# A change to a kernel

A Trainium2 kernel in raw Bass for eight cores. Each change is traced through the code before it is run; then its result is given, and at the end why.

## The inputs

From the reference program:

~~~python
D_MODEL = 1024
BATCH = 8
SEQ = 2048
DEPTH = 1
DEC_BATCH = 128
DEC_SEQ = 1
PAST_LEN = 16384
PAGE_SIZE = 128
PLE_DIM = 256
D_FF = 2816
CHUNK = 128
A_GROUPS = 4
A_GROUP_DIM = 128
A_WIDTH = A_GROUPS * A_GROUP_DIM
B_HEADS = 4
B_DK = 128
B_DV = 256
B_KW = B_HEADS * B_DK
B_VW = B_HEADS * B_DV
GATE_RANK = 16
GATE_NORM = 16.0
GLA_BLOCK = 32
EPS = 1e-6
IN_SIZES = (A_WIDTH, A_WIDTH, B_KW, B_KW, B_VW, B_VW, GATE_RANK, D_MODEL, D_MODEL)
IN_COLS = sum(IN_SIZES)
IN_SPLITS = tuple(int(s) for s in np.cumsum(IN_SIZES)[:-1])
kernel_name = "hybrid_gmlp_gla_macaron_step"
def setup_inputs(seed: int = 0) -> dict:
    key = jax.random.key(seed)
    ks = iter(jax.random.split(key, 40))
    def nrm(shape, scale):
        return jax.random.normal(next(ks), shape, jnp.float32) * scale
    def gain(shape):
        return 1.0 + nrm(shape, 0.02)
    L = DEPTH
    return {
        "x_prompt": nrm((BATCH, SEQ, D_MODEL), 1.0),
        "x_sample": nrm((DEC_BATCH, DEC_SEQ, D_MODEL), 1.0),
        "p_prompt": nrm((L, BATCH, SEQ, PLE_DIM), 1.0),
        "p_sample": nrm((L, DEC_BATCH, DEC_SEQ, PLE_DIM), 1.0),
        "state_gla": nrm((L, DEC_BATCH, B_HEADS, B_DK, B_DV), 0.1),
        "g_ffn1": gain((L, D_MODEL)),
        "w_ffn1_in": nrm((L, D_MODEL, 2 * D_FF), D_MODEL ** -0.5),
        "w_ffn1_out": nrm((L, D_FF, D_MODEL), D_FF ** -0.5),
        "g_mix": gain((L, D_MODEL)),
        "w_in": nrm((L, D_MODEL, IN_COLS), D_MODEL ** -0.5),
        "ln_v_g": gain((L, A_WIDTH)),
        "ln_v_b": nrm((L, A_WIDTH), 0.02),
        "w_spatial": nrm((L, A_GROUPS, CHUNK, CHUNK), CHUNK ** -0.5),
        "b_spatial": 1.0 + nrm((L, A_GROUPS, CHUNK), 0.02),
        "w_gate_up": nrm((L, GATE_RANK, B_KW), GATE_RANK ** -0.5),
        "b_gate": nrm((L, B_KW), 0.02),
        "g_gla_out": gain((L, B_DV)),
        "w_proj_a": nrm((L, A_WIDTH, D_MODEL), A_WIDTH ** -0.5),
        "w_proj_b": nrm((L, B_VW, D_MODEL), B_VW ** -0.5),
        "w_out": nrm((L, D_MODEL, D_MODEL), D_MODEL ** -0.5),
        "g_ffn2": gain((L, D_MODEL)),
        "w_ffn2_in": nrm((L, D_MODEL, 2 * D_FF), D_MODEL ** -0.5),
        "w_ffn2_out": nrm((L, D_FF, D_MODEL), D_FF ** -0.5),
        "g_ple": gain((L, D_MODEL)),
        "w_ple_gate": nrm((L, D_MODEL, D_MODEL), D_MODEL ** -0.5),
        "w_ple": nrm((L, PLE_DIM, D_MODEL), PLE_DIM ** -0.5),
        "g_final": gain((D_MODEL,)),
    }
~~~

## The kernel

This version passes the check below. Parts that the changes do not touch are left out, as marked.

~~~python
import math
from contextlib import ExitStack
import numpy as np
import concourse.bass as bass
import concourse.mybir as mybir
from concourse.bass_utils import run_bass_kernel_spmd
F32 = mybir.dt.float32
BF16 = mybir.dt.bfloat16
AF = mybir.ActivationFunctionType
ALU = mybir.AluOpType
EPS = 1e-6
NCORES = 8
D = 1024
KC = 8
# ... lines 15 to 18 left out
SLOT = 4096
NSLOT = 6
NT = 2
TCOLS = [912, 1152]
TFIRST = [0, 912]
SEGS = [[(0, 400), (400, 512)], [(0, 384), (384, 384), (768, 384)]]
NBLK = [7, 9]
BLK0 = [NS, 0]
GB0 = [0, 7]
C_GFFN1, C_GMIX, C_GFFN2, C_GPLE, C_GFIN, C_GGLA, NCOLS = 0, 8, 16, 24, 32, 40, 42
class Signal:
    def __init__(self, sem, step, earlier):
        self.sem, self.step, self.earlier = sem, step, earlier
        self.value, self.values = 0, {}
    def inc(self, *key):
        self.value += self.step
        assert key not in self.values, key
        self.values[key] = self.value
        return self.sem, self.step
# ... lines 38 to 44 stand in the diff
        self.bank, self.free = {}, [None] * len(tiles)
    def take(self, *key, free, keep=False):
        i = self.queue.pop(0)
        if not keep:
            self.queue.append(i)
        before, self.free[i] = self.free[i], free
        self.bank[key] = i
        return self.tiles[i], before
    def drop(self, *key):
        self.queue.append(self.bank[key])
# ... lines 55 to 68 stand in the diff
    def view(self, name, kc, ncols):
        s = self.earlier["slot"][name] if self.earlier else 0
        return self.tiles[s][:, 0:kc * ncols].rearrange("p (k n) -> p k n", k=kc)
    def loaded(self, name):
        s = self.earlier["slot"][name] if self.earlier else 0
        return self.loads[s].at(name)
    def used(self, name, key):
        self.last[name] = key
    def last_use(self, name):
        return self.earlier["last"][name] if self.earlier else ("none",)
class Ring:
    def __init__(self, tiles, earlier):
        self.tiles, self.earlier = tiles, earlier
        self.n, self.index, self.free = 0, {}, [None] * len(tiles)
    def take(self, key, free):
        i = self.n % len(self.tiles)
        self.n += 1
        before, self.free[i] = self.free[i], free
        self.index[key] = i
        return self.tiles[i], before
    def __call__(self, *key):
        return self.tiles[self.earlier[key] if self.earlier else 0]
def block_at(t, b):
    col = BLK0[t] + 128 * b
    for si, (c0, n) in enumerate(SEGS[t]):
# ... lines 94 to 103 left out
def last(t):
    return len(SEGS[t]) - 1
def gate_b_segs(t, half):
    order = list(range(len(SEGS[t])))
    return order[::-1] if (t, half) == (0, 0) else order
def ffn_order(f, t, G):
    segs, rows = range(len(SEGS[t])), range(min(4, JH - 4 * G))
    if (f, t, G) == (1, 0, 0):
# ... lines 112 to 118 left out
def build(earlier):
# ... lines 120 to 150 left out
    tables = {}
    with st:
        def sb(name, shape, dt):
            return st.enter_context(nc.sbuf_tensor("s_" + name, list(shape), dt))
        def signal(name, step=1):
            s = Signal(st.enter_context(nc.semaphore(name)), step, earlier["signals"][name] if earlier else None)
            tables.setdefault("signals", {})[name] = s.values
            return s
        def scratch(name, tiles):
            r = Ring(tiles, earlier["rings"][name] if earlier else None)
            tables.setdefault("rings", {})[name] = r.index
            return r
        zone = sb("zone", [128, 21888], F32)
        def zf(off, n):
            assert off % 4 == 0 and off // 4 + n <= 21888
# ... lines 166 to 169 left out
        ring = [sb(f"ring{i}", [128, SLOT], BF16) for i in range(NSLOT)]
# ... lines 171 to 190 left out
        assert CVF + 3072 >= 29184 + JH * 1824
# ... lines 192 to 200 left out
        rinv_t = [sb(f"rinv{i}", [128, 512], F32) for i in range(2)]
# ... lines 202 to 241 left out
        filled = signal("filled")
# ... lines 243 to 278 left out
        pled = signal("pled")
        yd = signal("yd")
        masks = signal("masks")
        slot_loads = [signal(f"slot{i}", 16) for i in range(NSLOT)]
        xl = {(t, si, i): signal(f"xl{t}{si}{i}", 16) for t in range(NT) for si in range(len(SEGS[t])) for i in range(2)}
        pl = signal("pl", 16)
        head = [signal("head0", 16), signal("head1", 16)]
        ccols = signal("ccols", 16)
        const = {n: signal("c_" + n, 16) for n in ("lng", "lnb", "wsf", "bcol", "w00", "brow", "wgu", "bg", "wlr")}
        s0l = [signal(f"s0l{i}", 16) for i in range(4)]
        s0s = [signal(f"s0s{i}", 16) for i in range(4)]
        ys = {(t, si): signal(f"ys{t}{si}", 16) for t in range(NT) for si in range(len(SEGS[t]))}
# ... lines 291 to 297 stand in the diff
        osq_of = scratch("osq", sqb)
        def rinv_tile(norm, t, si):
            if norm == "fin" and t == 0:
                return sqb[si][:].bitcast(F32)
            return rinv_of(norm, t, si)
        xv = xT_d.rearrange("(k p) n -> p k n", p=128)
        pv_ = pT_d.rearrange("(k p) n -> p k n", p=128)
        yv = yT_d.rearrange("(k p) n -> p k n", p=128)
        def wview(w_d, c0, ncols, kc=KC):
            return w_d.rearrange("(k p) n -> p k n", p=128)[:, 0:kc, c0:c0 + ncols]
        def pe_program(pe):
            late = []
            turn = [0]
            def attach(ins, event):
                if event is not None:
                    ins._wait_ge(*event)
            def stat_feed(norm, t, si, c):
                n = SEGS[t][si][1]
                if c == 0:
                    ps, before = bank.take("st", norm, t, si, free=rinvd.at(norm, t, si), keep=True)
                    if before is not None:
                        pe.wait_ge(*before)
                ins = pe.matmul(bank("st", norm, t, si)[:, 0:n], ones_b[:], sq_of(norm, t, si, c)[:, 0:n], start=(c == 0), stop=(c == KC - 1))
                ins._wait_ge(*squared.at(norm, t, si, c))
                ins.then_inc(*summed.inc(norm, t, si, c))
                if c == KC - 1:
                    bank.drop("st", norm, t, si)
            def stat_later(groups, *key):
                late.append((turn[0] + groups, key))
            def tick():
                turn[0] += 1
                while late and late[0][0] <= turn[0]:
                    stat_feed(*late.pop(0)[1])
            def project(key, free, piece, off, rhs, nkc, n, norm=None):
                ps, before = bank.take(*key, free=free)
                if norm is not None and before is not None:
                    pe.wait_ge(*before)
                for k in range(nkc):
                    ins = pe.matmul(ps[:, 0:n], piece[:, k, off:off + 128], rhs[:, k, :], start=(k == 0), stop=(k == nkc - 1))
                    if norm is not None:
# ... lines 338 to 340 left out
                ins.then_inc(*filled.inc(*key))
                tick()
            def ffn(f, t):
                norm = f"f{f}"
                for G in range(6):
                    if G < 5:
                        pg, pu, nj = ("fg", f, t, G), ("fu", f, t, G), 4
                        vg, vu = slots.view(pg, KC, 512), slots.view(pu, KC, 512)
                        if (f, t, G) != (1, 0, 0):
# ... lines 350 to 355 left out
                    for si, jj in ffn_order(f, t, G):
                            n = SEGS[t][si][1]
                            j = 4 * G + jj
                            first = (norm, t, si) if G == 0 and jj == 0 else None
                            if (f, t, G, si, jj) == (1, 0, 0, 0, 0):
                                pe.wait_ge(*head[0].at())
                                pe.wait_ge(*head[1].at())
                            if (f, t, G, si, jj) == (1, 0, 0, 0, 2):
# ... lines 364 to 366 left out
                            if G < 5 and si == 0 and jj == 0 and (f, t, G) != (1, 0, 0):
                                pe.wait_ge(*slots.loaded(pu))
                            project(("u", f, t, j, si), hd.at(f, t, j, si), vu, jj * 128, xn_v[t][si], KC, n)
                    slots.used(pg, ("u", f, t, j, last(t)))
                    slots.used(pu, ("u", f, t, j, last(t)))
                after = "mix" if f == 1 else "ple"
                for half in range(2):
                    for si, (c0, n) in enumerate(SEGS[t]):
                        if half == 0:
                            pe.wait_ge(*hd.at(f, t, JH - 1, si))
                        for c in range(4 * half, 4 * half + 4):
                            key = ("o", f, t, c, si)
                            ps, before = bank.take(*key, free=xadd.at("f", f, t, c, si))
                            for i, (j0, nj) in enumerate(WO_PIECES):
# ... lines 381 to 389 left out
                                slots.used(name, key)
                            ins.then_inc(*filled.inc(*key))
                            stat_later(3 if (c, si) == (KC - 1, last(t)) else 2, after, t, si, c)
# ... lines 393 to 408 left out
            def lowrank(t, si):
                n = SEGS[t][si][1]
                ps, before = bank.take("lr", t, si, free=lr_copied.at(t, si))
                if before is not None:
                    pe.wait_ge(*before)
                for k in range(KC):
                    ins = pe.matmul(ps[0:16, 0:n], wlr[:, k, :], xn_v[t][si][:, k, :], start=(k == 0), stop=(k == KC - 1))
                    ins._wait_ge(*xnd.at("mix", t, si, k))
                ins.then_inc(*filled.inc("lr", t, si))
                tick()
            def logits(t, si, hh):
                c0, n = SEGS[t][si]
                ps, before = bank.take("lg", t, si, hh, free=scand.at(t, si, hh))
                if before is not None:
# ... lines 423 to 432 left out
            def turn_k(t, b):
# ... lines 434 to 436 left out
                if before is not None:
# ... lines 438 to 453 left out
            def block_out(t, b):
# ... lines 455 to 458 left out
                for i in range(2):
                    ps, before = bank.take("ro", t, b, i, free=yod.at(t, b, i), keep=True)
                    if before is not None:
# ... lines 462 to 476 left out
            def block_state(t, b):
                outs = []
                for i in range(2):
                    ps, before = bank.take("sd", t, b, i, free=s_new.at(t, b, 2 * i + 1))
                    if before is not None:
# ... lines 482 to 488 left out
            def epi_sum(t, b):
                w = NS if b == "s" else 128
                ps, before = bank.take("rs", t, b, free=orms.at(t, b, "exp"))
                if before is not None:
# ... lines 493 to 514 left out
            step = [0]
            def sample_step():
                n = step[0]
                step[0] += 1
                if n == 0:
                    ps, before = bank.take("ro", 0, "s", free=yod.at(0, "s"), keep=True)
                    if before is not None:
# ... lines 522 to 524 left out
                if n < NS:
                    outs = []
                    for i in range(2):
                        ps, before = bank.take("so", n, i, free=s0new.at(n, 2 * i + 1))
                        if before is not None:
# ... lines 530 to 548 left out
            def recurrence(t):
# ... lines 550 to 573 left out
                for b in range(NBLK[t]):
                    si = block_at(t, b)[0]
                    phase = seg_blocks(t, si).index(b) if si < last(t) else None
                    block_out(t, b)
                    block_state(t, b)
                    if phase == 0:
                        lowrank(t, si + 1)
                    if phase == 1:
# ... lines 582 to 586 left out
                    if phase == 2:
# ... lines 588 to 594 left out
                    elif b in VA_EARLY[t]:
                        va_block(t, VA_EARLY[t].index(b))
                    if phase == 0:
# ... lines 598 to 609 left out
            def mixer(t):
# ... lines 611 to 655 left out
                if t == 0:
                    ps, before = bank.take("sg", 0, "s", free=mixed.at(0, "s", 3))
                    if before is not None:
# ... lines 659 to 683 left out
                for half in range(2):
# ... lines 685 to 687 left out
                    order = gate_b_segs(t, half)
                    for si in order:
                        c0, n = segs[si]
                        for c in range(4 * half, 4 * half + 4):
# ... lines 692 to 696 left out
                            if si == order[0] and c == 4 * half:
# ... lines 698 to 701 left out
                for si, (c0, n) in enumerate(segs):
                    pe.wait_ge(*mad.at("b", t, KC - 1, si))
                    for c in range(KC):
                        name = ("w", t, "out", c // 4)
                        if si == 0 and c % 4 == 0:
                            pe.wait_ge(*slots.loaded(name))
                        stat_later(3, "f2", t, si, c)
                        project(("mo", t, c, si), xadd.at("m", t, c, si), slots.view(name, KC, 512), c % 4 * 128, ma[t][:, :, c0:c0 + n], KC, n)
                        slots.used(name, ("mo", t, c, si))
            def ple(t):
                pe.wait_ge(*pl.at(t))
                for si, (c0, n) in enumerate(SEGS[t]):
                    for c in range(KC):
                        pg, pp = ("w", t, "pg", c // 4), ("w", t, "pl")
                        if si == 0 and c % 4 == 0:
                            pe.wait_ge(*slots.loaded(pg))
                        first = ("ple", t, si) if c == 0 else None
# ... lines 719 to 741 stand in the diff
                ffn(2, t)
                ple(t)
            while late:
                stat_feed(*late.pop(0)[1])
        def act_program(act):
            def sg_tile(key, free):
                tile, before = sg_of.take(key, free)
                if before is not None:
                    act.wait_ge(*before)
                return tile
            def square(norm, t, si, c):
                n = SEGS[t][si][1]
                tile, before = sq_of.take((norm, t, si, c), summed.at(norm, t, si, c))
                if before is not None:
                    act.wait_ge(*before)
                ins = act.activation(tile[:, 0:n], x_v[t][si][:, c, :], AF.Square, scale=1.0 / 32.0)
                if norm == "f1":
                    ins._wait_ge(*xl[t, si, c // 4].at())
                elif norm == "fin":
                    ins._wait_ge(*pled.at("x", t, c, si))
                elif norm == "f2":
                    ins._wait_ge(*xadd.at("m", t, c, si))
                else:
                    ins._wait_ge(*xadd.at("f", 1 if norm == "mix" else 2, t, c, si))
                ins.then_inc(*squared.inc(norm, t, si, c))
            def prefetch_ln():
                act.activation(dummy[0:1, 0:1], ones_b[0:1, 0:1], AF.Ln)
            def rinv(norm, t, si):
                n = SEGS[t][si][1]
                ps = bank("st", norm, t, si)
                ins = act.activation(ps[:, 0:n], ps[:, 0:n], AF.Ln, bias=EPS)
                ins._wait_ge(*summed.at(norm, t, si, KC - 1))
                ins.then_inc(*lnd.inc(norm, t, si))
                if norm == "fin" and t == 0:
                    tile = rinv_tile(norm, t, si)
                else:
                    tile, before = rinv_of.take((norm, t, si), yd.at(t, si, KC - 1) if norm == "fin" else xnd.at(norm, t, si, KC - 1))
                    if before is not None:
                        act.wait_ge(*before)
                ins = act.activation(tile[:, 0:n], ps[:, 0:n], AF.Exp, scale=-0.5)
                ins._wait_ge(*lnd.at(norm, t, si))
                ins.then_inc(*rinvd.inc(norm, t, si))
            def ffn(f, t):
# ... lines 785 to 792 stand in the diff
                for G in range(6):
                    for si, jj in ffn_order(f, t, G):
                            n = SEGS[t][si][1]
                            j = 4 * G + jj
                            tile = sg_tile(("f", f, t, j, si), hd.at(f, t, j, si))
                            ins = act.activation(tile[:, 0:n], bank("g", f, t, j, si)[:, 0:n], AF.Silu)
                            ins._wait_ge(*filled.at("g", f, t, j, si))
                            ins.then_inc(*gated.inc("f", f, t, j, si))
                prefetch_ln()
                after = "mix" if f == 1 else "ple"
                for half in range(2):
                    for si in range(len(SEGS[t])):
                        for c in range(4 * half, 4 * half + 4):
                            square(after, t, si, c)
                            if half == 1 and c == 4 and si > 0:
                                rinv(after, t, si - 1)
            def gates(kind, t, order, func, free):
                for c, si in order:
                    n = SEGS[t][si][1]
                    tile = sg_tile((kind, t, c, si), free(c, si))
                    key = ("gb", t, c, si) if kind == "gb" else ("gate", kind, t, c, si)
                    ins = act.activation(tile[:, 0:n], bank(*key)[:, 0:n], func)
                    ins._wait_ge(*filled.at(*key))
# ... lines 816 to 823 left out
            def decay_log(t, si, hh):
                n = SEGS[t][si][1]
                ps = bank("lg", t, si, hh)
                ins = act.activation(ps[:, 0:n], ps[:, 0:n], AF.Exp, scale=-1.0)
                ins._wait_ge(*filled.at("lg", t, si, hh))
                ins.then_inc(*decay.inc("e", t, si, hh))
                ins = act.activation(ps[:, 0:n], ps[:, 0:n], AF.Ln, bias=1.0)
                ins._wait_ge(*decay.at("e", t, si, hh))
                ins.then_inc(*decay.inc("lp", t, si, hh))
                if t == 0 and si == 0:
                    ins = act.activation(aTs[:, hh * 16:(hh + 1) * 16], ps[:, 0:NS], AF.Exp, scale=-1.0 / 16.0)
                    ins._wait_ge(*decay.at("lp", t, si, hh))
                    ins.then_inc(*decay.inc("a", hh))
# ... lines 837 to 865 left out
            def epi_squares(t, b):
                w = NS if b == "s" else 128
                tile, before = osq_of.take((t, b), filled.at("rs", t, b))
                if before is not None:
# ... lines 870 to 898 left out
                    ins.then_inc(*(s_cast.inc(gb) if hh == 3 else s_cast.inc(gb, hh)))
            step = [0]
            def sample_step():
                n = step[0]
                step[0] += 1
                if n < NS:
                    if n >= 2:
                        act.wait_ge(*filled.at("ro", 0, "s", n - 2))
                    ins = act.activation(snb[n % 2].rearrange("p h v -> p (h v)"), s0b[n % 4].rearrange("p h v -> p (h v)"), AF.Copy)
                    ins._wait_ge(*s0new.at(n, 3))
                    ins.then_inc(*sn_cast.inc(n))
                if n == NS + 1:
# ... lines 911 to 916 stand in the diff
                decay_exp(t, 0, 0)
# ... lines 918 to 924 stand in the diff
                if t == 0:
                    copy_v(0, "s")
                copy_k(t, 0)
                if t == 0:
                    copy_k(0, "s")
                copy_v(t, 2)
                for b in range(NBLK[t]):
                    si = block_at(t, b)[0]
                    phase = seg_blocks(t, si).index(b) if si < last(t) else None
# ... lines 934 to 949 stand in the diff
                        decay_exp(t, si + 1, 2)
                        decay_exp(t, si + 1, 3)
                    if b + 3 < NBLK[t]:
                        copy_v(t, b + 3)
                    if t == 0:
                        sample_step()
            def mixer(t):
                segs = SEGS[t]
                recurrence(t)
                blocks = ln_blocks(t)
                epi_rms(t, NBLK[t] - 1)
                for i, b in enumerate(blocks):
# ... lines 962 to 992 left out
                order = [(c, si) for half in range(2) for si in gate_b_segs(t, half) for c in range(4 * half, 4 * half + 4)]
                gates("b", t, order, AF.Sigmoid, lambda c, si: mad.at("b", t, c, si))
                prefetch_ln()
                for si in range(len(segs)):
                    for c in range(KC):
                        square("f2", t, si, c)
                        if si > 0 and c == 1:
                            rinv("f2", t, si - 1)
            def ple(t):
                rinv("ple", t, last(t))
                for si, (c0, n) in enumerate(SEGS[t]):
                    for c in range(KC):
                        if si > 0 and c == 2:
                            if t == 0:
                                rinv("f1", 1, 0)
                            rinv("fin", t, si - 1)
                        gates("p", t, [(c, si)], AF.Sigmoid, lambda c, si: pled.at("x", t, c, si))
                        if c > 0:
# ... lines 1011 to 1019 stand in the diff
            act.wait_ge(*init.at("ones_b"))
            prefetch_ln()
            for si in range(len(SEGS[0])):
                for c in range(KC):
                    square("f1", 0, si, c)
                if si < last(0):
                    rinv("f1", 0, si)
            for t in range(NT):
                ffn(1, t)
                mixer(t)
                ffn(2, t)
                ple(t)
            rinv("fin", 1, last(1))
        def dve_program(dve):
            gain = {"f1": C_GFFN1, "mix": C_GMIX, "f2": C_GFFN2, "ple": C_GPLE}
            def normalise(norm, t, si, ks):
                n = SEGS[t][si][1]
                for k in ks:
                    ins = dve.scalar_tensor_tensor(xn_v[t][si][:, k, :], x_v[t][si][:, k, :], cols[:, gain[norm] + k:gain[norm] + k + 1], rinv_tile(norm, t, si)[:, 0:n], ALU.mult, ALU.mult)
                    if k == 0:
                        ins._wait_ge(*rinvd.at(norm, t, si))
                    ins.then_inc(*xnd.inc(norm, t, si, k))
            def scale_y(t, si, ks):
                n = SEGS[t][si][1]
                x = x_v[t][si]
                for k in ks:
                    ins = dve.scalar_tensor_tensor(x[:, k, :], x[:, k, :], cols[:, C_GFIN + k:C_GFIN + k + 1], rinv_tile("fin", t, si)[:, 0:n], ALU.mult, ALU.mult)
                    if k == 0:
                        ins._wait_ge(*rinvd.at("fin", t, si))
                    ins.then_inc(*yd.inc(t, si, k))
            def ffn(f, t):
# ... lines 1051 to 1056 stand in the diff
                for G in range(6):
                    for si, jj in ffn_order(f, t, G):
                            c0, n = SEGS[t][si]
                            j = 4 * G + jj
                            if (f, t, j) == (1, 1, 9) and si == 0:
                                dve.wait_ge(*ys[0, 0].at())
                                dve.wait_ge(*ys[0, 1].at())
                            if (f, t, j) == (2, 0, JH - 1) and si == 0:
                                dve.wait_ge(*cvs.at())
                            dve.wait_ge(*gated.at("f", f, t, j, si))
# ... lines 1067 to 1073 stand in the diff
                                    scale_y(0, y[0], [y[1]])
                                y_left = y_left[2:]
                after = "mix" if f == 1 else "ple"
                for half in range(2):
                    for si, (c0, n) in enumerate(SEGS[t]):
                        for c in range(4 * half, 4 * half + 4):
                            x = x_v[t][si][:, c, :]
                            ins = dve.scalar_tensor_tensor(x, bank("o", f, t, c, si)[:, 0:n], 0.5, x, ALU.mult, ALU.add)
                            ins._wait_ge(*filled.at("o", f, t, c, si))
                            ins.then_inc(*xadd.inc("f", f, t, c, si))
                            if half == 1 and si > 0 and c in (5, 6):
                                normalise(after, t, si - 1, range(4 * (c - 5), 4 * (c - 5) + 4))
# ... lines 1086 to 1094 left out
            def scan(t, si, hh):
                p0, n = prompt_cols(t, si)
                if hh >= 2:
                    dve.wait_ge(*decay.at("al", t, si, hh - 2))
                elif si > 0:
                    dve.wait_ge(*decay.at("al", t, si - 1, hh + 2))
                elif t > 0:
                    dve.wait_ge(*decay.at("al", t - 1, last(t - 1), hh + 2))
                else:
                    dve.wait_ge(*masks.at("WsT"))
                    dve.wait_ge(*init.at("starts1"))
                if t == 0 and si == 0:
                    dve.wait_ge(*decay.at("a", hh))
                ins = dve.tensor_tensor_scan(cum_t[hh % 2][:, 0:n], starts[:, 0:n], bank("lg", t, si, hh)[:, p0:p0 + n], 0.0, ALU.mult, ALU.add)
                ins._wait_ge(*decay.at("lp", t, si, hh))
                ins.then_inc(*scand.inc(t, si, hh))
# ... lines 1111 to 1164 left out
                    ins.then_inc(*yod.inc(t, b, i))
            def make_kmask(n):
                if n >= 2:
                    dve.wait_ge(*filled.at("so", n - 2))
                ins = dve.tensor_scalar(kmask[n % 2][:, :], ks_s[:, :], idsmp[:, n:n + 1], None, ALU.mult)
                ins._wait_ge(*kstd.at(0, "s"))
                ins.then_inc(*kmd.inc(n))
            step = [0]
            def sample_step():
                n = step[0]
                step[0] += 1
                if n >= NS:
# ... lines 1177 to 1183 stand in the diff
                    src = bank("so", n, hh // 2)[:, hh % 2 * 256:hh % 2 * 256 + 256]
                    ins = dve.scalar_tensor_tensor(s0[:, hh, :], s0[:, hh, :], aTs[:, hh * 16 + n:hh * 16 + n + 1], src, ALU.mult, ALU.add)
                    if hh == 0:
                        ins._wait_ge(*filled.at("so", n))
                    ins.then_inc(*s0new.inc(n, hh))
                if n + 1 < NS:
                    make_kmask(n + 1)
            def recurrence(t):
                copy_v(t, 0)
                scan(t, 0, 0)
                scan(t, 0, 1)
                copy_v(t, 1)
                scan(t, 0, 2)
                scan(t, 0, 3)
                if t == 0:
                    copy_v(0, "s")
                for hh in range(4):
                    take_q(t, 0, hh)
                    take_k(t, 0, hh)
                    normalise("mix", t, last(t), range(2 * hh, 2 * hh + 2))
                copy_v(t, 2)
# ... lines 1205 to 1210 stand in the diff
                    update_state(t, b)
                    if phase == 1:
                        scan(t, si + 1, 2)
                        scan(t, si + 1, 3)
                        take_q(t, si + 1, 0)
                        take_k(t, si + 1, 0)
                        take_q(t, si + 1, 1)
                    if phase == 2:
                        take_k(t, si + 1, 1)
                        take_q(t, si + 1, 2)
                        take_k(t, si + 1, 2)
                        take_q(t, si + 1, 3)
# ... lines 1223 to 1233 stand in the diff
                    if t == 0:
                        sample_step()
                epi_norm(t, NBLK[t] - 1)
            def mixer(t):
                segs = SEGS[t]
                blocks = ln_blocks(t)
                recurrence(t)
                if t == 1:
                    for hh in range(4):
                        ins = dve.tensor_scalar(Sf[:, hh, :], Sf[:, hh, :], alast[:, hh, 15:16], None, ALU.mult)
                        if hh == 0:
                            ins._wait_ge(*s_new.at(1, NBLK[1] - 1, 3))
# ... lines 1246 to 1340 left out
                for si, (c0, n) in enumerate(segs):
                    for c in range(KC):
# ... lines 1343 to 1346 left out
                        if si > 0 and 3 <= c < 7:
                            normalise("f2", t, si - 1, range(2 * c - 6, 2 * c - 4))
            def ple(t):
                for si, (c0, n) in enumerate(SEGS[t]):
                    for c in range(KC):
                        if si == 0 and 1 <= c <= 4:
                            normalise("ple", t, last(t), range(2 * c - 2, 2 * c))
# ... lines 1354 to 1362 left out
                        if t == 0 and si > 0 and 3 <= c < 7:
                            normalise("f1", 1, 0, range(2 * c - 6, 2 * c - 4))
# ... lines 1365 to 1386 left out
            scale_y(1, last(1), range(KC))
        def pool_program(pool):
            def room(name):
                tile, landed, before = slots.take(name)
                if before is not None:
                    pool.wait_ge(*filled.at(*slots.last_use(before)))
                return tile, landed
            def load(name, src, kc, ncols):
                tile, landed = room(name)
                view = tile[:, 0:kc * ncols].rearrange("p (k n) -> p k n", k=kc)
                pool.dma_start(out=view, in_=src).then_inc(*landed.inc(name))
            def ffn_group(f, t, G):
                w = w1i_d if f == 1 else w2i_d
                load(("fg", f, t, G), wview(w, G * 512, 512), KC, 512)
                load(("fu", f, t, G), wview(w, DFF + G * 512, 512), KC, 512)
            def first_group():
                pieces = [(("fg", 1, 0, 0), 0), (("fu", 1, 0, 0), DFF)]
                views = []
                for i, (name, c0) in enumerate(pieces):
# ... lines 1406 to 1416 stand in the diff
                tile, landed = room(("fl", f, t))
                view = tile[:].rearrange("p (k n) -> p k n", k=KC)
                pool.dma_start(out=view[:, :, 0:256], in_=wview(w, 2560, 256)).then_inc(*landed.inc("gate half", f, t))
                pool.dma_start(out=view[:, :, 256:512], in_=wview(w, DFF + 2560, 256)).then_inc(*landed.inc(("fl", f, t)))
                for half in range(2):
                    for i, (j0, nj) in enumerate(WO_PIECES):
                        load(("wo", f, t, half, i), wo[:, j0:j0 + nj, half * 512:half * 512 + 512], nj, 512)
            def constants():
                pool.dma_start(out=lng[:], in_=lng_d.partition_broadcast(128)).then_inc(*const["lng"].inc())
                pool.dma_start(out=lnb[:], in_=lnb_d.partition_broadcast(128)).then_inc(*const["lnb"].inc())
                pool.dma_start(out=wsf, in_=wsT_d.rearrange("g s t -> s g t")).then_inc(*const["wsf"].inc())
                pool.dma_start(out=bcol[:], in_=bsp_d[:, 0].partition_broadcast(128), allow_slow_non_contiguous=True).then_inc(*const["bcol"].inc())
# ... lines 1429 to 1456 left out
            def ple(t):
                if t == 0:
                    pool.wait_ge(*filled.at("ro", 0, "s", NS - 1))
                else:
                    pool.wait_ge(*filled.at("proj", "p", 0, KC - 1, last(0)))
# ... lines 1462 to 1466 left out
            for t in range(NT):
                for G in range(5):
                    if t == 0 and G == 0:
                        first_group()
                    else:
                        ffn_group(1, t, G)
                    if t == 0 and G == 2:
# ... lines 1474 to 1476 left out
                for G in range(5):
                    ffn_group(2, t, G)
                ffn_rest(2, t)
                ple(t)
        def sp_program(sp):
            def load_x(t, si):
                c0, n = SEGS[t][si]
                c0 += TFIRST[t]
                for i in range(2):
                    sp.dma_start(out=x_v[t][si][:, 4 * i:4 * i + 4, :], in_=xv[:, 4 * i:4 * i + 4, c0:c0 + n]).then_inc(*xl[t, si, i].inc())
            def store_y(t, si):
                c0, n = SEGS[t][si]
                c0 += TFIRST[t]
                sp.wait_ge(*yd.at(t, si, KC - 1))
                sp.dma_start(out=yv[:, :, c0:c0 + n], in_=x_v[t][si]).then_inc(*ys[t, si].inc())
            def load_s0(n):
                i = n % 4
                if n >= 4:
                    sp.wait_ge(*s0s[i].at(n - 4))
                    sp.wait_ge(*sn_cast.at(n - 4))
# ... lines 1497 to 1503 stand in the diff
                load_s0(n)
            for n in range(NS):
                if n + 3 < NS:
                    load_s0(n + 3)
                sp.wait_ge(*s0new.at(n, 3))
                sp.dma_start(out=ss_d[n].rearrange("h k v -> k h v"), in_=s0b[n % 4]).then_inc(*s0s[n % 4].inc(n))
            sp.wait_ge(*cvd.at())
            sp.dma_start(out=cv_d, in_=cvf).then_inc(*cvs.inc())
            for i in range(4):
                sp.wait_ge(*s0s[i].at(12 + i))
            sp.wait_ge(*sn_cast.at(NS - 1))
            sp.wait_ge(*cvs.at())
            sp.wait_ge(*filled.at("sg", 0, "s"))
            load_x(1, 0)
            sp.wait_ge(*filled.at("o", 2, 0, KC - 1, 1))
# ... lines 1519 to 1522 left out
            sp.wait_ge(*s_fin.at(3))
            sp.dma_start(out=sp_d.rearrange("h k v -> k h v"), in_=Sf[:]).then_inc(*spo.inc())
# ... lines 1525 to 1528 left out
            for i in range(4):
                sp.wait_ge(*yd.at(1, 2, 2 * i + 1))
                sp.dma_start(out=yv[:, 2 * i:2 * i + 2, c0:c0 + n], in_=x_v[1][2][:, 2 * i:2 * i + 2, :]).then_inc(*ys[1, 2].inc(i))
            for si in range(2):
                sp.wait_ge(*ys[0, si].at())
            for si in range(2):
                sp.wait_ge(*ys[1, si].at())
            sp.wait_ge(*ys[1, 2].at(3))
            sp.wait_ge(*cvs.at())
            sp.wait_ge(*spo.at())
            for i in range(4):
                sp.wait_ge(*s0s[i].at(12 + i))
        block = st.enter_context(nc.Block())
        block.tensor(pe_program)
        block.scalar(act_program)
        block.vector(dve_program)
        block.gpsimd(pool_program)
        block.sync(sp_program)
        tables["slots"] = {"slot": slots.slot, "last": slots.last}
    return nc, tables
# ... lines 1549 to 1555 stand in the diff
    f = np.float32
    xp = np.asarray(inp["x_prompt"], f)
    xs = np.asarray(inp["x_sample"], f)
    pp = np.asarray(inp["p_prompt"], f)[0]
    ps_ = np.asarray(inp["p_sample"], f)[0]
    stg = np.asarray(inp["state_gla"], f)[0]
    def colpack(g):
        return np.ascontiguousarray(np.asarray(g, f).reshape(-1, 128).T)
    cols = np.concatenate([colpack(inp["g_ffn1"][0]), colpack(inp["g_mix"][0]), colpack(inp["g_ffn2"][0]),
                           colpack(inp["g_ple"][0]), colpack(inp["g_final"]), colpack(inp["g_gla_out"][0])], axis=1)
    shared = {
        "cols": np.ascontiguousarray(cols, f),
# ... lines 1568 to 1596 left out
def kernel(**inputs):
# ... lines 1598 to 1605 left out
    sp = np.stack([r[i]["sp_out"] for i in range(NCORES)])[None].astype(np.float32)
    ss = np.concatenate([r[i]["ss_out"] for i in range(NCORES)])[None].astype(np.float32)
    cv = np.concatenate([r[i]["cv_out"] for i in range(NCORES)])[None, :, None, :].astype(np.float32)
    return (np.ascontiguousarray(y_prompt), np.ascontiguousarray(y_sample), np.ascontiguousarray(sp),
            np.ascontiguousarray(ss), np.ascontiguousarray(cv))
~~~

## The check

Each version is built for the chip and then run in the instruction-level simulator with its race detector on. The run must end, and the outputs must be finite and agree with the reference within bounds. A version can fail by a data race, a semaphore race, a deadlock, NaN or inf, wrong values, a read of memory that it has not written, or a refusal by the build. The simulator fills memory that was never written with NaN and refuses most reads of bytes that still belong to an earlier tile.

## Change 1, to the kernel above

~~~diff
--- before.py
+++ after.py
@@ -38,7 +38,7 @@
     def at(self, *key):
         if self.earlier is None:
             return self.sem, self.step
-        return self.sem, self.earlier[key]
+        return self.sem, self.earlier.get(key, self.step)
 class Banks:
     def __init__(self, tiles):
         self.tiles, self.queue = tiles, list(range(len(tiles)))
@@ -55,14 +55,17 @@
     def __call__(self, *key):
         return self.tiles[self.bank[key]]
 class Slots:
-    def __init__(self, tiles, loads, earlier):
-        self.tiles, self.loads, self.earlier = tiles, loads, earlier
-        self.n, self.slot, self.last = 0, {}, {}
-        self.order = []
+    def __init__(self, tiles, loads, earlier, used_up):
+        self.tiles, self.loads, self.earlier, self.used_up = tiles, loads, earlier, used_up
+        self.held = [None] * len(tiles)
+        self.slot, self.last, self.order = {}, {}, []
     def take(self, name):
-        s = self.n % len(self.tiles)
-        before = self.order[self.n - len(self.tiles)] if self.n >= len(self.tiles) else None
-        self.n += 1
+        def end(i):
+            if self.held[i] is None:
+                return -1
+            return self.used_up.get(self.last_use(self.held[i]), len(self.order)) if self.earlier else self.order.index(self.held[i])
+        s = min(range(len(self.tiles)), key=end)
+        before, self.held[s] = self.held[s], name
         self.slot[name] = s
         self.order.append(name)
         return self.tiles[s], self.loads[s], before
@@ -291,7 +294,7 @@
         cvs = signal("cvs", 16)
         spo = signal("spo", 16)
         bank = Banks(psum)
-        slots = Slots(ring, slot_loads, earlier["slots"] if earlier else None)
+        slots = Slots(ring, slot_loads, earlier["slots"] if earlier else None, earlier["signals"]["filled"] if earlier else {})
         sq_of = scratch("sq", sq_t)
         rinv_of = scratch("rinv", rinv_t)
         sg_of = scratch("sg", sg_t)
@@ -719,23 +722,25 @@
                         project(("gate", "p", t, c, si), gated.at("p", t, c, si), slots.view(pg, KC, 512), c % 4 * 128, xn_v[t][si], KC, n, norm=first)
                         if si == 0 and c == 0:
                             pe.wait_ge(*slots.loaded(pp))
-                        stat_later(5, "fin", t, si, c)
-                        if t == 0 and si == 0:
-                            stat_later(5, "f1", 1, 0, c)
+                        if c > 0:
+                            stat_later(3, "fin", t, si, c - 1)
+                        if t == 0:
+                            stat_later(4, "f1", 1, si, c)
                         if t == 0 and si == 1 and c >= 4:
-                            stat_later(5, "f1", 1, 1, 2 * c - 8)
-                            stat_later(5, "f1", 1, 1, 2 * c - 7)
+                            stat_later(4, "f1", 1, 2, 2 * c - 8)
+                            stat_later(4, "f1", 1, 2, 2 * c - 7)
+                        if c == KC - 1:
+                            stat_later(4, "fin", t, si, c)
                         project(("proj", "p", t, c, si), pled.at("t", t, c, si), slots.view(pp, 2, 1024), c * 128, pTb[:, :, c0:c0 + n], 2, n)
                         slots.used(pg, ("gate", "p", t, c, si))
                         slots.used(pp, ("proj", "p", t, c, si))
-                if t == 0:
-                    for c in range(KC):
-                        stat_later(2 + c // 2, "f1", 1, 2, c)
             pe.wait_ge(*init.at("ones_b"))
             for c in range(KC):
                 stat_feed("f1", 0, 0, c)
-            for c in range(KC):
-                stat_later(1 + c // 2, "f1", 0, 1, c)
+            for c in range(4):
+                stat_feed("f1", 0, 1, c)
+            for c in range(4, KC):
+                stat_later(2, "f1", 0, 1, c)
             for t in range(NT):
                 ffn(1, t)
                 mixer(t)
@@ -785,8 +790,6 @@
                 norm = f"f{f}"
                 if t > 0 and f == 1:
                     rinv("f1", t, 1)
-                    for c in range(KC):
-                        square("f1", t, 2, c)
                 rinv(norm, t, last(t))
                 if t > 0 and f == 1:
                     rinv("fin", t - 1, last(t - 1))
@@ -911,6 +914,7 @@
                     epi_squares(0, "s")
             def recurrence(t):
                 copy_lr(t, 0)
+                rinv("mix", t, last(t))
                 decay_log(t, 0, 0)
                 decay_log(t, 0, 1)
                 copy_v(t, 0)
@@ -918,7 +922,6 @@
                 decay_log(t, 0, 2)
                 decay_exp(t, 0, 1)
                 decay_log(t, 0, 3)
-                rinv("mix", t, last(t))
                 decay_exp(t, 0, 2)
                 copy_v(t, 1)
                 decay_exp(t, 0, 3)
@@ -934,16 +937,17 @@
                     epi_squares(t, b)
                     if phase == 0:
                         copy_lr(t, si + 1)
-                        decay_log(t, si + 1, 0)
                     if phase == 1:
                         decay_log(t, si + 1, 2)
                         decay_log(t, si + 1, 3)
                     state_cast(t, b)
+                    if phase == 0:
+                        decay_log(t, si + 1, 0)
+                        decay_log(t, si + 1, 1)
                     if b + 1 < NBLK[t]:
                         copy_k(t, b + 1)
                         epi_rms(t, b)
                     if phase == 0:
-                        decay_log(t, si + 1, 1)
                         decay_exp(t, si + 1, 0)
                         decay_exp(t, si + 1, 1)
                     if phase == 1:
@@ -1011,9 +1015,11 @@
                             square("fin", t, si, c - 1)
                         if t == 0 and si == 0:
                             square("f1", 1, 0, c)
-                        if t == 0 and si == 1 and c >= 4:
-                            square("f1", 1, 1, 2 * c - 8)
-                            square("f1", 1, 1, 2 * c - 7)
+                        if t == 0 and si == 1:
+                            square("f1", 1, 1, c)
+                            if c >= 4:
+                                square("f1", 1, 2, 2 * c - 8)
+                                square("f1", 1, 2, 2 * c - 7)
                     if si == last(t):
                         prefetch_ln()
                     square("fin", t, si, KC - 1)
@@ -1051,6 +1057,7 @@
                 norm = f"f{f}"
                 if f == 1 and t == 0:
                     normalise(norm, 0, 0, range(KC))
+                    normalise(norm, 0, 1, range(KC))
                 if f == 1 and t == 1:
                     normalise(norm, 1, 1, range(KC))
                 y_left = [(si, k) for si in range(2) for k in range(KC)] if (f, t) == (1, 1) else []
@@ -1067,7 +1074,7 @@
                             ins = dve.tensor_tensor(h_v(t, j)[:, c0:c0 + n], sg_of("f", f, t, j, si)[:, 0:n], bank("u", f, t, j, si)[:, 0:n], ALU.mult)
                             ins._wait_ge(*filled.at("u", f, t, j, si))
                             ins.then_inc(*hd.inc(f, t, j, si))
-                            if G == 0 and si == 0 and j < 2:
+                            if G == 0 and si == 0 and j < 2 and (f, t) != (1, 0):
                                 normalise(norm, t, last(t), range(4 * j, 4 * j + 4))
                             if y_left and (G, si) > (0, 0):
                                 for y in y_left[0:2]:
@@ -1177,7 +1184,6 @@
                     return
                 s0 = s0b[n % 4]
                 if n == 0:
-                    make_kmask(0)
                     dve.wait_ge(*decay.at("a", 3))
                 dve.wait_ge(*s0l[n % 4].at(n))
                 for hh in range(4):
@@ -1205,6 +1211,8 @@
                 if t == 0:
                     dve.wait_ge(*masks.at("maskT"))
                 mask_scores(t, 0)
+                if t == 0:
+                    make_kmask(0)
                 for b in range(NBLK[t]):
                     si = block_at(t, b)[0]
                     phase = seg_blocks(t, si).index(b) if si < last(t) else None
@@ -1223,11 +1231,10 @@
                         take_k(t, si + 1, 3)
                     if b + 3 < NBLK[t]:
                         copy_v(t, b + 3)
-                    if phase == 0:
-                        scan(t, si + 1, 0)
                     if b + 1 < NBLK[t]:
                         mask_scores(t, b + 1)
                     if phase == 0:
+                        scan(t, si + 1, 0)
                         scan(t, si + 1, 1)
                     if b + 1 < NBLK[t]:
                         epi_norm(t, b)
@@ -1406,11 +1413,10 @@
                     tile, landed = room(name)
                     views.append((tile[:].rearrange("p (k n) -> p k n", k=KC), landed))
                     pool.dma_start(out=views[i][0][:, :, 0:256], in_=wview(w1i_d, c0, 256)).then_inc(*head[i].inc())
-                pool.wait_ge(*head[1].at())
+                pool.wait_ge(*xl[0, 1, 1].at())
                 for i, (name, c0) in enumerate(pieces):
                     view, landed = views[i]
                     pool.dma_start(out=view[:, :, 256:512], in_=wview(w1i_d, c0 + 256, 256)).then_inc(*landed.inc(name))
-                pool.wait_ge(*xl[0, 1, 1].at())
             def ffn_rest(f, t):
                 w = w1i_d if f == 1 else w2i_d
                 wo = (w1o_d if f == 1 else w2o_d).rearrange("(j p) n -> p j n", p=128)
@@ -1497,7 +1503,6 @@
                 sp.dma_start(out=s0b[i], in_=st_d[n].rearrange("h k v -> k h v")).then_inc(*s0l[i].inc(n))
             load_x(0, 0)
             sp.dma_start(out=cols[:], in_=cols_d).then_inc(*ccols.inc())
-            sp.wait_ge(*head[1].at())
             load_x(0, 1)
             sp.wait_ge(*filled.at("g", 1, 0, 12, 0))
             for n in range(3):
@@ -1549,7 +1554,9 @@
 def build_program():
     _, tables = build(None)
     nc, again = build(tables)
-    assert again == tables
+    while again != tables:
+        tables = again
+        nc, again = build(tables)
     return nc
 _CACHE = {}
 def _prep_inputs(inp):
~~~

### Trace

1. Hunks in order.
 - `Signal.at` falls back to `self.step` for a missing key.
 - `Slots.take` picks the held slot that ends first, using the `filled` table. It touches `ring[0..5]` and `slot0..5`.
 - `Slots(...)` gets `used_up`.
 - PE `ple` feeds "fin" after 3 or 4 groups and "f1" of tile 1 after 4. Segment (1,1) now goes one c per trip and (1,2) two per trip for c>=4. The trailing (1,2) loop goes.
 - PE start feeds c 0..3 of ("f1",0,1) at once and the rest after 2 groups.
 - ACT `ffn` loses the (1,2) squares and `ple` gains them.
 - ACT `recurrence` moves `rinv("mix",t,last)` and the phase 0 `decay_log`.
 - DVE normalises (0,1) at the start, and moves `make_kmask(0)` and `scan(t,si+1,0)`.
 - Pool waits `xl[0,1,1]` before the second halves. SP no longer waits on `head[1]`.
 - `build_program` iterates to a fixed point.

2. Does the builder loop end? `last` and `filled` come from the PE program and do not depend on slots. Build 1 has `earlier=None`, so `end` is `order.index` and slots go 0..5, then oldest first. Build 2 chooses by real ends, and build 3 repeats that choice. The slot semaphore values are recorded by the slot really taken, so the loop leaves once `again == tables`, with every view and wait taken from a matching table. During build 2 a view may point at the old slot, but that `nc` is discarded.

3. Could the fallback hide a wait on an increment that does not exist? Among the rearranged keys are squared/summed ("f1",1,2,c), ("f1",1,1,c) and xnd("f1",0,1,k). For (1,2), c=4..7 gives 2c-8 and 2c-7, that is 0..7 once each. For (1,1), c=0..7 gives each once. `normalise("f1",0,1,range(KC))` is matched by `(f, t) != (1, 0)` on the old call, so there is neither a duplicate (the assert would fire) nor a gap.

4. Can the new slot choice overwrite a piece still in use? Pool waits `filled.at(*slots.last_use(before))` on the piece really held in s, and that increment sits on the piece's last matmul or on a later one. The Trainium skill's TensorE page states that matmuls complete in program order, so earlier reads of that piece are over. The next DMA on `slot{s}` follows that use, which follows PE's wait for the previous load. No wait can be met by another load's increments. fg and fu share one key, and the tie goes to the lower index.

5. Can Pool block on a piece whose last use needs a later load? At load n (n>6) the new scheme has evicted n-7 pieces, so at least one of the first n-6 is still held. The minimum end is therefore no larger than the largest end round robin had already waited for by then. Pool is never later than in the passing order.

6. Startup. SP issues x(0,0), cols and x(0,1) without waiting. Pool issues two head DMAs, then waits for `xl[0,1,1]`, which depends on nobody. The second halves write columns 256:512 on `landed`, while the heads write 0:256 on `head[i]`, so bytes and semaphores are disjoint.

7. Start of the statistics. PE feeds (0,0) c0..7, then (0,1) c0..3. ACT squares (0,0), runs `rinv`, then squares (0,1), which is the same order. c4..7 are due at turn 2, after g and u of j=0. Those groups need only xnd("f1",0,0) and `head`. ACT then runs `rinv("f1",0,1)` ahead of the first Silu, and DVE's new `normalise` waits on it before any `hd`. Nothing in the first two groups needs `hd`, so this is acyclic if `ffn_order(1,0,0)` starts with segment 0; its body is left out, but the head waits name (0,0) as the first.

8. `ple(0)`, segment 1, middle trip c=5. ACT order: gate 5, square fin 4, f1(1,1,5), f1(1,2,2), f1(1,2,3). PE `late` order is the same. At c=7 ACT does fin 6, (1,1,7), (1,2,6), (1,2,7), fin 7, and PE appends the same sequence. The size of the `sq` ring is not printed. If gate c is local turn 2c+1, the fin entry is due at 2c+4 and the f1 entries at 2c+5. While ACT is stalled among the squares of trip c, PE can pass gate c+2 and feeds tiles already squared, each feed releasing the next. The ring size does not matter.

9. Banks. Three groups may be held now: fin(0,1), f1(1,1), f1(1,2). If `psum` has eight tiles, five rotate. Gate c+2 then reuses the bank of proj c-1, which DVE can free because gate c-1 is done. Each statistic has its own bank through `keep=True`, so one `start` cannot clear another group's bits.

10. `rinv("f1",1,0)` stands at segment 1, c==2. The c=7 entries appended at turn 15 are due at 19, the gate of c=1 in segment 1. That comes before gate 2, so it is met.

11. Into `ffn(1,1)`. With T as the gate of c=7, the last entries are due at T+4. ACT runs three `rinv` before any Silu, so g, u and one more group must pass without it. Would the third group need xnd("f1",1,1)? The old (1,2) entries were due as late as T+6, and DVE then normalised (1,1) behind `rinv("f1",1,1)` due at T+5. The first groups must therefore already be segment 0, and T+4 is easier. Their banks come from proj 5, gate 6 and proj 6, all freed in `ple`.

12. Do the earlier (1,2) squares need data that SP loads too late? The load lines 1519 to 1522 are left out. Formerly these squares preceded `rinv("fin",0,1)` in ACT order, and DVE's tile 0 `scale_y` followed `normalise("f1",1,2)`. Loading (1,2) behind either `store_y(0,...)` would have locked the old kernel, so the load precedes them. Each square waits on its own `xl`.

13. `rinv("mix",t,last)` before the decay logs needs summed c=7, due two groups after the last "o". `lowrank` ticks after `xnd` of segment 0. PE can issue several groups on banks that `xadd` freed without needing a decay. The tile wait is on a long finished normalise. The recurrence head is left out, but nothing printed makes these groups wait for ACT beyond `copy_lr`.

14. Phase 0: ACT now waits for lg(si+1,1) before `copy_k(b+1)` and `epi_rms(b)`. PE's order at 598 to 609 is left out. A cycle would need PE to consume this block's `copy_k(b+1)` or `orms` before logits 1, and those feed `block_state(b+1)` and the next norm. DVE's `scan(.,0)` still follows `decay.at("lp",...)` and precedes `decay_exp`.

15. `make_kmask(0)` before the loop waits `kstd.at(0,"s")`. ACT's `copy_k(0,"s")` stands before its loop and needs no DVE work beyond `mask_scores(0)`. `kmask[0]` has no earlier reader. `idsmp`'s writer is not printed, and no idsmp wait was dropped. The `decay.at("a",3)` wait still guards the `aTs` reads.

16. Weighing: no printed line yields a cycle, an unguarded write or a duplicate key. The riskiest new access is Pool's write into the slot chosen by `end`, closed by `pool.wait_ge(*filled.at(*slots.last_use(before)))`. What remains is a deadlock in the unprinted PE order of phase 0 or around `idsmp`. The forecast is that the version passes.

Verdict before the run: it passes the check (chance of passing: 83 in 100).

### Result

The version passed the check. It also gave the right result on a Trainium2 chip.

## Why change 1 passed

A near version deadlocked:

~~~text
DeadlockException: Deadlock detected!
simulate(): machine quiescent with 25 timeline(s) still parked — deadlock:
  Core 0: ACT waits for PE, PE waits for ACT.
  Core 0: ACT is stuck at I-10486 (EventSemaphore, just before kernel.py:761): summed (Sem101) is 88 and must be >= 90. PE I-41
~~~

From that version to this one:

~~~diff
--- before.py
+++ after.py
@@ -723,12 +723,13 @@
                         if si == 0 and c == 0:
                             pe.wait_ge(*slots.loaded(pp))
-                        stat_later(5, "fin", t, si, c)
-                        if t == 0 and si == 0:
-                            stat_later(5, "f1", 1, 0, c)
-                        if t == 0 and si == 1:
-                            stat_later(5, "f1", 1, 1, c)
-                            if c >= 4:
-                                stat_later(6, "f1", 1, 2, 2 * c - 8)
-                                stat_later(6, "f1", 1, 2, 2 * c - 7)
+                        if c > 0:
+                            stat_later(3, "fin", t, si, c - 1)
+                        if t == 0:
+                            stat_later(4, "f1", 1, si, c)
+                        if t == 0 and si == 1 and c >= 4:
+                            stat_later(4, "f1", 1, 2, 2 * c - 8)
+                            stat_later(4, "f1", 1, 2, 2 * c - 7)
+                        if c == KC - 1:
+                            stat_later(4, "fin", t, si, c)
                         project(("proj", "p", t, c, si), pled.at("t", t, c, si), slots.view(pp, 2, 1024), c * 128, pTb[:, :, c0:c0 + n], 2, n)
                         slots.used(pg, ("gate", "p", t, c, si))
~~~

The riskiest place is the `"sq"` ring in `ple(0)`, segment 1. `square` waits until the tile's previous square is summed. `late` is a first-in list, and PE feeds only its head. Queuing the squares in ACT's order is therefore safe for any ring length, as long as PE can reach each entry's due turn without anything that ACT issues behind the stalled square. Another order is safe only while ACT can still reach every square that PE feeds next.

For c = 4 to 7, ACT issues fin c-1, f1(1,1,c), two f1(1,2) squares, and then fin c, after the next gate or, for c = 7, after the loop. The passing version appends exactly that: `stat_later(3, "fin", t, si, c - 1)`, then the f1 entries, with fin 7 last.

The near version queued `stat_later(5, "fin", t, si, c)` ahead of f1(1,1,c). The counts fit: 64 summed for four norms of tile 0, 16 in segment 0, and 8 for c = 0 to 3 make 88. Next come fin 4 (89) and f1(1,1,4) (90). With 88 summed, the head of `late` is fin 4, which ACT has not squared, while ACT waits for 90 to reuse f1(1,1,4)'s tile for fin 4. The message is cut off before it names PE's own wait, but PE cannot reach 90 without feeding fin 4 first.

The ring length is left out. Three tiles fit: two would already lock the original kernel, where fin 4 follows two f1(1,1) squares, and four would not ask for 90 there. In the original kernel only two squares stood between fin 3 and fin 4, so three tiles sufficed.

The rule comes from the code, and the message confirms it.

The trace in hindsight. The forecast was right. Step 8 decided it: it compared ACT's squares with PE's `late` entries trip by trip, including fin 7 last, and found "PE appends the same sequence". That order is exactly what the near version lacks. The recounts hold: 15 + 4 = 19 in step 10, and in step 11 T+4 against the old T+6 and T+5.

Steps 7, 9, 11, 12, 13, 14 and 15 lean on left-out lines or on a bank count not printed. The pass settles for this program the doubts on the phase 0 order, the tile 1 loads and `idsmp`. The trace named no fault, so none is left to compare.

To carry over. When squares are added to or moved in a loop where one engine fills a small tile ring and another drains it through a first-in list, write both sequences for one trip and its successor. Check that the consumer never waits for an item that the producer issues only after reusing a tile still undrained.
